# A change to a kernel

A Trainium2 kernel in Tile for eight cores. Each change is traced through the code before it is run; then its result is given, and at the end why.

## The inputs

From the reference program:

~~~python
D_MODEL = 1024
BATCH = 1
SEQ = 2048
DEPTH = 1
MIX_WIDTH = D_MODEL
CONV_WIDTH = MIX_WIDTH // 2
SSM_WIDTH = MIX_WIDTH - CONV_WIDTH
CONV_KERNEL = 31
SSM_GROUP = 16
SSM_GROUPS = SSM_WIDTH // SSM_GROUP
SSM_STATE = 64
IN_COLS = 2 * CONV_WIDTH + SSM_WIDTH
FFN_HIDDEN = ((8 * D_MODEL + 3 * 256 - 1) // (3 * 256)) * 256
DT_MIN = 1e-3
DT_MAX = 1e-1
NORM_EPS = 1e-6
kernel_name = "hybrid_conformer_s5_parallel_encoder"
~~~

The reference program's inputs, by name, type and shape, before any split over the cores:

~~~text
x: bfloat16 [1, 2048, 1024]
mix_norm_pre: bfloat16 [1, 1024]
mix_norm_post: bfloat16 [1, 1024]
w_in: bfloat16 [1, 1024, 1536]
conv_dw_w: bfloat16 [1, 31, 512]
conv_dw_b: bfloat16 [1, 512]
conv_ln_g: bfloat16 [1, 512]
conv_ln_b: bfloat16 [1, 512]
ssm_a_re: bfloat16 [1, 2, 32, 64]
ssm_a_im: bfloat16 [1, 2, 32, 64]
ssm_log_dt: bfloat16 [1, 2, 32]
ssm_b_re: bfloat16 [1, 2, 32, 64, 16]
ssm_b_im: bfloat16 [1, 2, 32, 64, 16]
ssm_c_re: bfloat16 [1, 2, 32, 16, 64]
ssm_c_im: bfloat16 [1, 2, 32, 16, 64]
ssm_d: bfloat16 [1, 512]
ssm_glu_w: bfloat16 [1, 512, 512]
ssm_glu_b: bfloat16 [1, 512]
w_out: bfloat16 [1, 1024, 1024]
ffn_norm_pre: bfloat16 [1, 1024]
ffn_norm_post: bfloat16 [1, 1024]
ffn_w_gate: bfloat16 [1, 1024, 2816]
ffn_w_up: bfloat16 [1, 1024, 2816]
ffn_w_down: bfloat16 [1, 2816, 1024]
~~~

## The kernel

This version passes the check below. Parts that the changes do not touch are left out, as marked.

~~~python
import contextlib
import numpy as np
import ml_dtypes
import concourse.bass as bass
import concourse.tile as tile
from concourse import mybir
from concourse.libnrt import PhysicalAddress, get_dma_mask_from_physical, logical_to_physical_core_id
F32 = mybir.dt.float32
BF16 = mybir.dt.bfloat16
ALU = mybir.AluOpType
ACTF = mybir.ActivationFunctionType
NB = 2
T = 8 * NB
NC = 2048 // T
NK = T + 1 + NC
EPS = 1e-6
TWO_PI = 2.0 * np.pi
SIN_SCALE = 6.283185
MAGIC = 1.5 * 2.0 ** 23
def input_shard_spec():
    return {}
def kernel(tc, ins, outs):
    nc = tc.nc
    out = outs[0]
    PE, DVE, ACT, POOL = nc.tensor, nc.vector, nc.scalar, nc.gpsimd
# ... lines 26 to 31 left out
    kk_np = np.tile(np.concatenate([np.arange(T + 1), T * np.arange(NC)]).astype(np.float32)[None], (128, 1))
    consts_np = np.concatenate([ident_np, mask8_np, shift_np, kk_np], axis=1).astype(ml_dtypes.bfloat16)
    NCON = consts_np.shape[1]
    consts_d = nc.inline_tensor(consts_np, name="consts_d")
    sync_dep = mybir.DependencyInfo(mybir.DependencyClass.Sync, mybir.DependencyReason.SCHED_ONLY)
    def after(load, inst):
        tc.add_manual_dep(load.ins, inst.ins.name, sync_dep, reason="keeps the DMA engines free for a send")
    with tc.sbuf_pool(name="sb", bufs=1) as sb, \
# ... lines 40 to 43 left out
        ea = early_stack.enter_context(tc.sbuf_pool(name="ea", bufs=1))
        def bank(dt=F32, cols=512):
            return psp.tile([128, cols], dt, name="ps", tag="ps")
        def slow(eng, out_, in_):
            return eng.dma_start(out=out_, in_=in_, allow_slow_non_contiguous=True)
        def chan_vec(name, n, behind=None):
            t_ = sb.tile([128, n], BF16, name="v_" + name)
            ld = slow(nc.sync, t_[:], ins[name][0].rearrange("(k p) -> p k", p=128))
            if behind is not None:
                after(ld, behind)
            return t_
        def chan_load(name, pat, behind):
            t_ = sb.tile([128, 4], BF16, name="v_" + name)
            after(slow(nc.sync, t_[:], ins[name][0].rearrange(pat, c=4)), behind)
            return t_
        QO, QN = 16, 48
        T0 = ea.tile([16, QN + 15, 8], BF16, name="T0")
        POOL.memset(T0[:], 0.0)
        pid = nc.sync.partition_id()
        mine = bass.ds(pid, 1)
        pid_g = POOL.partition_id()
        mine_g = bass.ds(pid_g, 1)
        consts = sb.tile([128, NCON], BF16, name="consts")
        nc.scalar.dma_start(out=consts[:], in_=consts_d[:])
        ident = consts[:, 0:128]
        mask8 = consts[:, 128:136]
        shift = consts[:, 136:488]
        kk = consts[:, 488:488 + NK]
        def taps_load(j):
            w_ = ins["conv_dw_w"][0].rearrange("k (a s h c) -> s h k a c", a=2, s=8, c=4)[mine]
            slow(nc.sync, T0[8 * j:8 * j + 8, QO - j:QO - j + 31, :].rearrange("h k (a c) -> h k a c", a=2),
                 w_.rearrange("o h k a c -> (o h) k a c"))
        ACT.preload_act_table_set("exp_and_others")
        X = sb.tile([128, 2, 1024], BF16, name="X")
        xv = ins["x"][0].rearrange("(t n r) d -> r n t d", t=2, n=128, r=8)
        for t in range(2):
            nc.sync.dma_start(out=X[:, t, :], in_=xv[mine, :, t, :].rearrange("o n d -> (o n) d"))
            taps_load(t)
        winv = ins["w_in"][0].rearrange("(k p) c -> p k c", p=128)
        win = {}
        def win_load(sec):
            win[sec] = ea.tile([128, 8, 512], BF16, name=f"win{sec}")
            for h in range(2 if sec else 1):
                ks = slice(4 * h, 4 * h + 4) if sec else slice(0, 8)
                nc.sync.dma_start(out=win[sec][:, ks], in_=winv[:, ks, sec:sec + 512])
        win_u = [ea.tile([128, 4, 512], BF16, name=f"win_u{i}") for i in range(2)]
        def win_u_load(i):
            nc.sync.dma_start(out=win_u[i][:], in_=winv[:, 4 * i:4 * i + 4, 1024:1536])
        a_raw = sb.tile([128, 2, 4], BF16, name="a_raw")
        ldt = sb.tile([128, 4], BF16, name="ldt")
        Bt = ea.tile([128, 2, 4, 16], BF16, name="Bt")
        Crow = ea.tile([128, 2, 64], BF16, name="Crow")
        v = ins["ssm_log_dt"][0].rearrange("d (cp c2 s) -> s c2 (d cp)", cp=2, c2=2)
        for c2 in range(2):
            slow(nc.sync, ldt[c2 * 64:(c2 + 1) * 64, :], v[mine, c2].to_broadcast([64, 4]))
        g_pre = chan_vec("mix_norm_pre", 8)
        win_u_load(0)
        win_u_load(1)
        for i, nm in enumerate(("ssm_a_re", "ssm_a_im")):
            v = ins[nm][0].rearrange("d (cp c2 s) p -> s c2 p (d cp)", cp=2, c2=2)
            for c2 in range(2):
                slow(POOL, a_raw[c2 * 64:(c2 + 1) * 64, i, :],
                     v[mine_g, c2].rearrange("o p x -> (o p) x"))
        half_pi = sb.tile([128, 1], F32, name="half_pi")
        POOL.memset(half_pi[:], float(np.pi / 2))
        mhalf = sb.tile([128, 2], F32, name="mhalf")
        POOL.memset(mhalf[:], -0.5)
        ones = sb.tile([128, 128], BF16, name="ones")
        POOL.memset(ones[:], 1.0 / 512)
        for i, nm in enumerate(("ssm_b_re", "ssm_b_im")):
            v = ins[nm][0].rearrange("d (cp c2 s) p h -> s c2 p (d cp) h", cp=2, c2=2)
            for c2 in range(2):
                slow(nc.sync, Bt[c2 * 64:(c2 + 1) * 64, i], v[mine, c2].rearrange("o p x h -> (o p) x h"))
        win_load(512)
        for i, nm in enumerate(("ssm_c_re", "ssm_c_im")):
            v = ins[nm][0].rearrange("d (g s) h p -> s (d g) h p", g=4)
            slow(nc.sync, Crow[:, i, :], v[mine].rearrange("o x h p -> (o x) h p"))
        dv = ins["ssm_d"][0].rearrange("(c s h) -> s h c", c=4, s=8)
        dc0 = sb.tile([16, 4], BF16, name="dc0")
        slow(nc.sync, dc0[:], dv[mine].rearrange("o h c -> (o h) c"))
        win_load(0)
        junk = sb.tile([128, 1024], BF16, name="junk")
        def rstd_of(ss, parts, eps, name):
            r = wk.tile([128, 1], F32, name="rs_" + name)
            m = wk.tile([128, 1], F32, name="rm_" + name)
            if parts == 2:
                DVE.scalar_tensor_tensor(out=m[:], in0=ss[:, 0:1], scalar=eps, in1=ss[:, 1:2],
                                         op0=ALU.add, op1=ALU.add)
            else:
                DVE.tensor_scalar(out=m[:], in0=ss[:, 0:1], scalar1=eps, scalar2=None, op0=ALU.add)
            POOL.tensor_tensor(out=r[:], in0=m[:], in1=mhalf[:, 0:1], op=ALU.pow)
            return r
        def square_sum(src, ss, i, j=0):
            ACT.activation(out=junk[:, j:j + src.shape[-1]], in_=src, func=ACTF.Square, scale=1.0 / 32,
                           accum_out=ss[:, i:i + 1])
        def diagonal(r):
            d = wk.tile([128, 128], BF16, name="dgx")
            DVE.tensor_scalar(out=d[:], in0=ident, scalar1=r[:, 0:1], scalar2=None, op0=ALU.mult)
            return d
        def transposed(xs, d):
            pt = (bank(), bank())
            for k in range(8):
                PE.matmul(pt[k // 4][:, k % 4 * 128:(k % 4 + 1) * 128], lhsT=xs[:, k * 128:(k + 1) * 128], rhs=d[:],
                          start=True, stop=True)
            return pt
        def evacuate_v(pt, dst, t, g):
            DVE.tensor_tensor(out=dst[:, 0:4, t * 128:(t + 1) * 128],
                              in0=pt[0][:, 0:512].rearrange("p (k n) -> p k n", k=4),
                              in1=g[:, 0:4].unsqueeze(2).to_broadcast([128, 4, 128]), op=ALU.mult)
        def evacuate_a(pt, dst, t, gf):
            for k in range(4, 8):
                ACT.activation(out=dst[:, k, t * 128:(t + 1) * 128], in_=pt[1][:, (k - 4) * 128:(k - 3) * 128],
                               func=ACTF.Copy, scale=gf[:, k:k + 1])
        def evacuate(pt, dst, t, g, gf):
            evacuate_v(pt, dst, t, g)
            evacuate_a(pt, dst, t, gf)
        def warm(n):
            wb = bank()
            for _ in range(n):
                PE.matmul(wb[:], lhsT=ident, rhs=consts[:, 0:512], start=True, stop=True)
        tqp = bank()
        warm(2)
        for s in range(8):
            lo, hi = (0, QN) if s == 0 else (max(0, QO - 1 - 2 * s), QO + 31 - 2 * s)
            PE.matmul(tqp[:, 8 * lo:8 * hi], lhsT=shift[0:16, 112 - 16 * s:240 - 16 * s],
                      rhs=T0[:, 2 * s + lo:2 * s + hi, :].rearrange("p q e -> p (q e)"),
                      start=(s == 0), stop=(s == 7), skip_group_check=True)
        Tq = ea.tile([128, QN, 8], BF16, name="Tq")
        gpre_f = sb.tile([128, 8], F32, name="gpre_f")
        hT = ea.tile([128, 8, 256], BF16, name="hT")
        sqs = [sb.tile([128, 2], F32, name=f"sqx{t}") for t in range(2)]
        npar = [0]
        def par(n=4, nm=None):
            npar[0] += 1
            return sb.tile([128, n], F32, name=nm or f"par{npar[0]}")
        def tt(o, a, b, op, eng=DVE):
            eng.tensor_tensor(out=o, in0=a, in1=b, op=op)
        def ts(o, a, s1, s2, o0, o1=None, eng=DVE):
            if o1 is None:
                eng.tensor_scalar(out=o, in0=a, scalar1=s1, scalar2=None, op0=o0)
            else:
                eng.tensor_scalar(out=o, in0=a, scalar1=s1, scalar2=s2, op0=o0, op1=o1)
        are, aim = a_raw[:, 0, :], a_raw[:, 1, :]
        xr, th, trn, rnd, fr, afr, sh, ch, lm, tmp, den = (par() for _ in range(11))
        mag = ea.tile([128, 4, T + 1], F32, name="mag")
        ang = ea.tile([128, 4, NK], F32, name="ang")
        angr = ea.tile([128, 4, NK], F32, name="angr")
        absa = ea.tile([128, 4, NK], F32, name="absa")
        Sn = ea.tile([128, 4, T + 1], F32, name="Sn")
        Cs = ea.tile([128, 4, T + 1], F32, name="Cs")
        Cb = ea.tile([128, 4, NC], BF16, name="Cb")
        S2 = ea.tile([128, 4, 2, NC], BF16, name="S2")
        kb = lambda a, b: kk[:, a:b].unsqueeze(1).to_broadcast([128, 4, b - a])
        pb = lambda v, n: v[:].unsqueeze(2).to_broadcast([128, 4, n])
        K1 = slice(0, T + 1)
        K2 = slice(T + 1, NK)
        dt_ = sb.tile([128, 4], F32, name="dt_")
        rst = []
        junk_v = sb.tile([128, 512], BF16, name="junk_v")
        dgs, pts = [], []
        for t in range(2):
            square_sum(X[:, t, 0:512], sqs[t], 0)
            DVE.scalar_tensor_tensor(out=junk_v[:], in0=X[:, t, 512:1024], scalar=1.0 / 1024, in1=X[:, t, 512:1024],
                                     op0=ALU.mult, op1=ALU.mult, accum_out=sqs[t][:, 1:2])
            rst.append(rstd_of(sqs[t], 2, EPS, "n"))
        ACT.activation(out=dt_[:], in_=ldt[:], func=ACTF.Exp)
        dgs.append(diagonal(rst[0]))
        tt(xr[:], are, dt_[:], ALU.mult)
        tt(trn[:], aim, dt_[:], ALU.mult)
        tt(mag[:], kb(0, T + 1), pb(xr, T + 1), ALU.mult)
        ACT.activation(out=th[:], in_=xr[:], func=ACTF.Tanh, scale=0.5)
        ACT.activation(out=mag[:], in_=mag[:], func=ACTF.Exp)
        ACT.copy(out=Tq[:].rearrange("p q e -> p (q e)"), in_=tqp[:, 0:8 * QN])
        ACT.preload_act_table_set("silu_and_others")
        ts(trn[:], trn[:], float(1.0 / TWO_PI), None, ALU.mult)
        dgs.append(diagonal(rst[1]))
        ts(rnd[:], trn[:], MAGIC, -MAGIC, ALU.add, ALU.add)
        DVE.tensor_copy(out=gpre_f[:], in_=g_pre[:])
        tt(fr[:], trn[:], rnd[:], ALU.subtract)
        tt(tmp[:], aim, aim, ALU.mult)
        tt(ang[:, :, K1], kb(0, T + 1), pb(fr, T + 1), ALU.mult)
        pts = [transposed(X[:, t, :], dgs[t]) for t in range(2)]
        evacuate_v(pts[0], hT, 0, g_pre)
        DVE.scalar_tensor_tensor(out=afr[:], in0=fr[:], scalar=-1.0, in1=fr[:], op0=ALU.mult, op1=ALU.max)
        evacuate_v(pts[1], hT, 1, g_pre)
        ts(angr[:, :, K1], ang[:, :, K1], MAGIC, -MAGIC, ALU.add, ALU.add)
        ts(den[:], th[:], -1.0, 1.0, ALU.mult, ALU.add)
        tt(ang[:, :, K1], ang[:, :, K1], angr[:, :, K1], ALU.subtract)
        DVE.reciprocal(out=den[:], in_=den[:])
        DVE.scalar_tensor_tensor(out=absa[:, :, K1], in0=ang[:, :, K1], scalar=-1.0, in1=ang[:, :, K1],
                                 op0=ALU.mult, op1=ALU.max)
        tt(lm[:], are, are, ALU.mult)
        uT = ea.tile([128, 4, 256], BF16, name="uT")
        cT = ea.tile([128, 4, 256], BF16, name="cT")
        U = ea.tile([128, 4, 256], BF16, name="U")
        Cc = ea.tile([128, 4, 256], BF16, name="Cc")
        ZS = ea.tile([128, 4, 256], BF16, name="ZS")
        CS = ea.tile([128, 4, 256], BF16, name="CS")
        Zr = ea.tile([128, 4, 256], BF16, name="Zr")
        Cr = ea.tile([128, 4, 256], BF16, name="Cr")
        A2A = "R (S h) c n -> S (R h) c n"
        def win_cols(k, sec, ct):
            if sec == 1024:
                return win_u[k // 4][:, k % 4, ct * 128:(ct + 1) * 128]
            return win[sec][:, k, :].rearrange("p (a q c) -> p a c q", a=2, c=4)[:, ct // 4, ct % 4]
        with tc.collective(replica_groups=groups, shared_outs=[U[:], Cc[:], Zr[:], Cr[:]], sems=4) as cc:
            s_u, s_c, s_z, s_k = cc.sems
            def exchange_halves(dst, src, sem):
                inc = 0
                for b in range(2):
                    r_ = slice(b * 64, b * 64 + 64)
                    inc += cc.remote_dma_broadcast_einops(dst[r_], src[r_], remote_sem=sem, rearrange=A2A, sizes={"h": 8})
                cc.wait_inc(sem, inc, acquire=[dst[:]])
                return cc.last_trigger
            def exchange(dst, src, sem):
                inc = cc.remote_dma_broadcast_einops(dst[:], src[:], remote_sem=sem, rearrange=A2A, sizes={"h": 16})
                cc.wait_inc(sem, inc, acquire=[dst[:]])
                return cc.last_trigger
            XS = ea.tile([128, 4, 2, NC + 2], BF16, name="XS")
            POOL.memset(XS[:, :, :, 0:1], 0.0)
            POOL.memset(XS[:, :, :, NC + 1:NC + 2], 0.0)
            CM = ea.tile([128, 8, 3, 16, 8], BF16, name="CM")
            def conv_matrix(e):
                w_ = Tq[:, :, e].rearrange("p (d t) -> p d t", t=16)[:, :, ::-1]
                POOL.tensor_tensor(out=CM[:, e], in0=w_.unsqueeze(3).to_broadcast([128, 3, 16, 8]),
                                   in1=mask8.unsqueeze(1).unsqueeze(1).to_broadcast([128, 3, 16, 8]), op=ALU.mult)
            tt(ang[:, :, K2], kb(T + 1, NK), pb(fr, NC), ALU.mult, POOL)
            ts(angr[:, :, K2], ang[:, :, K2], MAGIC, -MAGIC, ALU.add, ALU.add, POOL)
            ACT.activation(out=sh[:], in_=fr[:], func=ACTF.Sin, scale=SIN_SCALE / 2)
            ACT.activation(out=ch[:], in_=afr[:], func=ACTF.Sin, scale=-SIN_SCALE / 2, bias=half_pi[:])
            evacuate_a(pts[0], hT, 0, gpre_f)
            ACT.activation(out=Sn[:], in_=ang[:, :, K1], func=ACTF.Sin, scale=SIN_SCALE)
            ACT.activation(out=Cs[:], in_=absa[:, :, K1], func=ACTF.Sin, scale=-SIN_SCALE, bias=half_pi[:])
            evacuate_a(pts[1], hT, 1, gpre_f)
            Pr = ea.tile([128, 4, T + 1], F32, name="Pr")
            Pi = ea.tile([128, 4, T + 1], F32, name="Pi")
            E1, q1, q2, w1, w2 = par(), par(), par(), par(8), par(8)
            cq2 = sb.tile([128, 2, 4], F32, name="cq2")
# ... lines 282 to 287 left out
            DVE.reciprocal(out=lm[:], in_=lm[:])
            ts(tmp[:], q1[:], -1.0, 1.0, ALU.mult, ALU.add)
            DVE.scalar_tensor_tensor(out=sm, in0=E1[:], scalar=1.0, in1=q2[:], op0=ALU.add, op1=ALU.mult)
            tt(tmp[:], tmp[:], E1[:], ALU.mult)
# ... lines 292 to 301 left out
            PrE = ea.tile([128, 4, T + 1, 16], BF16, name="PrE")
            PiE = ea.tile([128, 4, T + 1, 16], BF16, name="PiE")
            bq = ea.tile([128, 4, 2, 2, 16], BF16, name="bq")
            bt = [ea.tile([128, 2, 4, 16], F32, name=f"bt{i}") for i in range(2)]
            for i, w_ in enumerate((w1v, w1v[:, ::-1])):
                tt(bt[i][:], Bt[:], w_.unsqueeze(3).to_broadcast([128, 2, 4, 16]), ALU.mult)
            tt(bq[:].rearrange("p x a b h -> p x (a b) h")[:, :, ::3], bt[0][:, 0].unsqueeze(2).to_broadcast([128, 4, 2, 16]),
               bt[0][:, 1].unsqueeze(2).to_broadcast([128, 4, 2, 16]), ALU.subtract)
            tt(bq[:, :, 0, 1], bt[1][:, 0], bt[1][:, 1], ALU.add)
            DVE.scalar_tensor_tensor(out=bq[:, :, 1, 0], in0=bt[1][:, 0], scalar=-1.0, in1=bt[1][:, 1], op0=ALU.mult, op1=ALU.subtract)
            def spread(d, P_, E_, copy):
                copy(out=E_[:, 2 * d:2 * d + 2], in_=P_[:, 2 * d:2 * d + 2].unsqueeze(3).to_broadcast([128, 2, T + 1, 16]))
            S5 = [128, 2, 2, T, 16]
            def product(o_, d, x, E_, q, w_, sel, eng=DVE):
                tt(o_[:, x], E_[:, 2 * d + x, sel].unsqueeze(1).to_broadcast([128, 2, T, 16]),
                   q[:, 2 * d + x, w_].unsqueeze(2).to_broadcast([128, 2, T, 16]), ALU.mult, eng)
            spread(0, Pr, PrE, ACT.copy)
            spread(0, Pi, PiE, ACT.copy)
            tt(ang[:, :, K2], ang[:, :, K2], angr[:, :, K2], ALU.subtract, POOL)
            spread(1, Pi, PiE, POOL.tensor_copy)
            tB1 = ea.tile(S5, BF16, name="tB1")
            product(tB1, 1, 0, PiE, bq, 1, slice(0, T), POOL)
            up_ = [bank() for _ in range(4)]
            def u_part(ct, ks, ts_=slice(0, 256)):
                for k in ks:
                    PE.matmul(up_[ct][:, ts_], lhsT=win_cols(k, 1024, ct), rhs=hT[:, k, ts_],
                              start=(k == 0 and ts_.start == 0), stop=(k == 7), skip_group_check=True)
            for ct in range(4):
                u_part(ct, range(4), slice(0, 128))
            for ct in range(4):
                u_part(ct, range(4), slice(128, 256))
            for ct in range(4):
                u_part(ct, range(4, 8))
            for ct in range(4):
                ACT.copy(out=uT[:, ct, :], in_=up_[ct][:, 0:256])
            t_u = exchange(U, uT, s_u)
            spread(1, Pr, PrE, POOL.tensor_copy)
            product(tB1, 1, 1, PiE, bq, 1, slice(0, T), POOL)
            gluw = ea.tile([128, 4, 512], BF16, name="gluw")
            wout = ea.tile([128, 8, 1024], BF16, name="wout")
            gpost = sb.tile([128, 1024], BF16, name="gpost")
            ld = nc.sync.dma_start(out=gluw[:], in_=ins["ssm_glu_w"][0].rearrange("(c q) j -> q c j", c=4))
            after(ld, t_u)
            ld = nc.sync.dma_start(out=wout[:, 0:4, :], in_=ins["w_out"][0, 0:512].rearrange("(q c) j -> q c j", c=4))
            after(ld, t_u)
            gf_pre = chan_vec("ffn_norm_pre", 8, t_u)
            cln_g, cln_b = chan_load("conv_ln_g", "(q c) -> q c", t_u), chan_load("conv_ln_b", "(q c) -> q c", t_u)
            glu_b = chan_load("ssm_glu_b", "(c q) -> q c", t_u)
            cbias = sb.tile([128, 4], BF16, name="cbias")
            v = ins["conv_dw_b"][0].rearrange("(a s h c) -> s a h c", a=2, s=8, c=4)
            for a in range(2):
                after(slow(nc.sync, cbias[a * 64:a * 64 + 64], v[mine, a].to_broadcast([8, 8, 4])), t_u)
            ld = nc.sync.dma_start(out=wout[:, 4:8, :], in_=ins["w_out"][0, 512:1024].rearrange("(c q) j -> q c j", c=4))
            after(ld, t_u)
            wgv = ins["ffn_w_gate"][0].rearrange("(k p) c -> p k c", p=128)
            wuv = ins["ffn_w_up"][0].rearrange("(k p) c -> p k c", p=128)
            wdv = ins["ffn_w_down"][0].rearrange("(k p) c -> p k c", p=128)
            HC = (5, 5, 6, 6)
            wgc, wuc = [None] * 4, [None] * 4
            def ffn_tiles(i, pool):
                c0, c1 = sum(HC[:i]) * 128, sum(HC[:i + 1]) * 128
                wgc[i] = pool.tile([128, 8, c1 - c0], BF16, name=f"wg{i}", tag=f"wg{i}")
                wuc[i] = pool.tile([128, 8, c1 - c0], BF16, name=f"wu{i}", tag=f"wu{i}")
            def ffn_load(i, which, ks=slice(0, 8), behind=None):
                c0, c1 = sum(HC[:i]) * 128, sum(HC[:i + 1]) * 128
                w_, v_ = (wgc, wgv) if which == 0 else (wuc, wuv)
                ld = nc.sync.dma_start(out=w_[i][:, ks], in_=v_[:, ks, c0:c1])
                if behind is not None:
                    after(ld, behind)
            GT, OT = ([ea.tile([128, 2, 2, T, 16], BF16, name=f"{nm}{d}") for d in range(2)] for nm in ("GT", "OT"))
            def table(dst, d, q, sel, op, eng=DVE, tB=None):
                tA = wk.tile(S5, BF16, name="tA")
                made = tB is not None
                tB = tB if made else wk.tile(S5, BF16, name="tB")
                for x in range(2):
                    product(tA, d, x, PrE, q, 0, sel, eng)
                    if not made:
                        product(tB, d, x, PiE, q, 1, sel, eng)
                tt(dst[d][:], tA[:], tB[:], op, eng)
            rev = slice(T - 1, None, -1)
            rr = ea.tile([128, 2, 2, 2, NC], F32, name="rr")
            G = [ea.tile([128, 2, NB, 128], BF16, name=f"G{x}") for x in range(4)]
            def g_part(x):
                p = bank(BF16, 2 * NB * 128)
                for ri in range(2):
                    for i in range(NB):
                        o = (ri * NB + i) * 128
                        PE.transpose(p[:, o:o + 128], GT[x // 2][:, x % 2, ri, 8 * i:8 * i + 8, :].rearrange("p k h -> p (k h)"), ident)
                ACT.copy(out=G[x][:].rearrange("p a b c -> p (a b c)"), in_=p[:])
            table(GT, 0, bq, rev, ALU.add)
            ACT.activation(out=S2[:, :, 0, :], in_=ang[:, :, K2], func=ACTF.Sin, scale=SIN_SCALE)
            table(GT, 1, bq, slice(0, T), ALU.add, tB=tB1)
            gp = [bank() for _ in range(4)]
            def gate(ct, j, sec, ks=range(8)):
                for k in ks:
                    for a in range(2):
                        o = j * 256 + a * 128
                        for b in range(2):
                            PE.matmul(gp[ct][b * 64:b * 64 + 64, o:o + 128], lhsT=win_cols(k, sec, 4 * a + ct),
                                      rhs=hT[:, k, b::2], start=(k == 0 and a == 0), stop=(k == 7), tile_position=(0, b * 64),
                                      skip_group_check=True)
            tgs = [None] * 4
            def gate_tanh(ct):
                tg = ea.tile([128, 256], F32, name=f"tg{ct}")
                ACT.activation(out=tg[:], in_=gp[ct][:, 0:256], func=ACTF.Tanh, scale=0.5)
                tgs[ct] = tg
            gate(0, 0, 512, range(4))
            gate(1, 0, 512, range(4))
            gate(0, 0, 512, range(4, 8))
            gate(1, 0, 512, range(4, 8))
            ACT.activation(out=absa[:, :, K2], in_=ang[:, :, K2], func=ACTF.Abs)
            ACT.activation(out=Cb[:], in_=absa[:, :, K2], func=ACTF.Sin, scale=-SIN_SCALE, bias=half_pi[:])
            ct_ps = bank(BF16, 256)
            for i in range(2):
                for c2 in range(2):
                    PE.transpose(ct_ps[c2 * 64:(c2 + 1) * 64, i * 128:(i + 1) * 128], Crow[:, i, :], ident,
                                 tile_position=(0, c2 * 64))
            cq = ea.tile([128, 4, 2, 2, 16], BF16, name="cq")
            ctv = ct_ps[:].rearrange("p (i x c h) -> p i x c h", i=2, x=4, c=2)
            for c2 in range(2):
                rows = slice(c2 * 64, (c2 + 1) * 64)
                ACT.copy(out=cq[rows, :, :, 0], in_=ctv[rows, :, :, c2].rearrange("p i x h -> p x i h"))
            ts(cq[:, :, 0, 1], cq[:, :, 1, 0], -1.0, None, ALU.mult, eng=POOL)
            POOL.tensor_copy(out=cq[:, :, 1, 1], in_=cq[:, :, 0, 0])
            Dd = ea.tile([16, 4, 16], BF16, name="Dd")
            POOL.tensor_tensor(out=Dd[:], in0=ident[0:16, 0:16].unsqueeze(1).to_broadcast([16, 4, 16]),
                               in1=dc0[:].unsqueeze(2).to_broadcast([16, 4, 16]), op=ALU.mult)
            g_part(0)
            g_part(1)
            gate(2, 0, 512, range(6))
            g_part(2)
            g_part(3)
            gate(2, 0, 512, range(6, 8))
            table(OT, 0, cq, slice(1, T + 1), ALU.subtract)
            ts(S2[:, :, 1, :], S2[:, :, 0, :], -1.0, None, ALU.mult)
            for cp in range(2):
                POOL.tensor_copy(out=rr[:, cp].rearrange("p d r m -> p d (r m)"),
                                 in_=mag[:, cp::2, T:T + 1].to_broadcast([128, 2, 2 * NC]))
            POOL.memset(rr[:, :, :, :, 0:1], 0.0)
            table(OT, 1, cq, slice(T, 0, -1), ALU.subtract, POOL)
            for ct in range(4):
                for a in range(2):
                    conv_matrix(4 * a + ct)
            Uv = U[:].rearrange("p c (m i) -> p c i m", i=NB)
            Vs = ea.tile([128, 2, 2, 2, NC], BF16, name="Vs")
            for cp in range(2):
                vb = bank()
                for d in range(2):
                    x = 2 * d + cp
                    for ri in range(2):
                        for c2 in range(2):
                            ct = 2 * cp + c2
# ... lines 454 to 458 left out
                for d in range(2):
                    vv = vb[:, 2 * d * NC:(2 * d + 2) * NC].rearrange("p (r m) -> p r m", r=2)
                    ACT.copy(out=Vs[:, cp, d], in_=vv if d == 0 else vv[:, :, ::-1])
            Vm = ea.tile([128, 2, 2, 2, NC], BF16, name="Vm")
            Vt = ea.tile([128, 2, 2, 2, NC], BF16, name="Vt")
            zz = ea.tile([128, 2, 2, 2, NC], BF16, name="zz")
            fl = lambda v_: v_.rearrange("p x r m -> p (x r m)")
            gate_tanh(0)
            gate_tanh(1)
            coef = [(Cb[:, cp::2].unsqueeze(2).to_broadcast([128, 2, 2, NC]), S2[:, cp::2]) for cp in range(2)]
            def demodulate(cp):
                tt(Vm[:, cp], Vs[:, cp], coef[cp][0], ALU.mult)
                tt(Vt[:, cp], Vs[:, cp, :, ::-1, :], coef[cp][1], ALU.mult)
                tt(Vm[:, cp], Vm[:, cp], Vt[:, cp], ALU.add)
            def scan(cp):
                DVE.tensor_tensor_scan(out=fl(zz[:, cp]), data0=fl(rr[:, cp]), data1=fl(Vm[:, cp]), initial=0.0,
                                       op0=ALU.mult, op1=ALU.add)
            def modulate(cp):
                tt(Vm[:, cp], zz[:, cp], coef[cp][0], ALU.mult)
                tt(Vt[:, cp], zz[:, cp, :, ::-1, :], coef[cp][1], ALU.mult)
                tt(XS[:, cp, :, 1:NC + 1], Vm[:, cp, 0], Vt[:, cp, 0], ALU.subtract)
                tt(XS[:, 2 + cp, :, NC:0:-1], Vm[:, cp, 1], Vt[:, cp, 1], ALU.subtract)
            lngf = sb.tile([128, 2, 4], F32, name="lngf")
            POOL.tensor_copy(out=lngf[:, 0], in_=cln_g[:])
            POOL.tensor_copy(out=lngf[:, 1], in_=cln_b[:])
            gbh = sb.tile([128, 4], F32, name="gbh")
            ts(gbh[:], glu_b[:], 0.5, None, ALU.mult, eng=POOL)
            gfpre_f = sb.tile([128, 8], F32, name="gfpre_f")
            POOL.tensor_copy(out=gfpre_f[:], in_=gf_pre[:])
            def value(ct):
                gate(ct, 1, 0)
            def gated(ct):
                DVE.scalar_tensor_tensor(out=cT[:, ct, :], in0=tgs[ct][:], scalar=1.0, in1=gp[ct][:, 256:512],
                                         op0=ALU.add, op1=ALU.mult)
            w = (NB - 1) * 128
            def m_part(cp):
                mp = [bank(), bank()]
                for d in range(2):
                    x = 2 * d + cp
                    gblk = slice(T - 8, T) if d == 0 else slice(0, 8)
                    oblk = slice(0, T - 8) if d == 0 else slice(8, T)
                    for ri in range(2):
                        for c2 in range(2):
# ... lines 502 to 504 left out
                for c2 in range(2):
                    ct = 2 * cp + c2
                    ACT.copy(out=M[:, ct, NB:, :].rearrange("p j c -> p (j c)"), in_=mp[c2][:, 0:w])
                    ACT.copy(out=M[:, ct, 0:NB - 1, :].rearrange("p j c -> p (j c)"), in_=mp[c2][:, w:2 * w])
            klp = [bank(), bank()]
            for c2 in range(2):
                PE.matmul(klp[c2][:, 0:32], lhsT=shift[0:16, 0:128], rhs=Dd[:, c2::2, :], start=True, stop=False, skip_group_check=True)
            for d in range(2):
                for ct in range(4):
                    x, c2 = 2 * d + ct // 2, ct % 2
                    pr = slice(c2 * 64, c2 * 64 + 64)
                    blk = slice(T - 8, T) if d == 0 else slice(0, 8)
                    o = x * 16
                    for ri in range(2):
                        PE.matmul(klp[c2][:, o:o + 16], lhsT=GT[d][pr, x % 2, ri, blk, :].rearrange("p k h -> p (k h)"),
                                  rhs=cq[pr, x, 0, ri, :], start=(ri == 0 and d == 1), stop=(ri == 1), skip_group_check=True)
            gate(3, 0, 512)
            value(0)
            KL = ea.tile([128, 2, 64], BF16, name="KL")
            klv = KL[:].rearrange("p d (cp c2 h) -> p c2 d cp h", cp=2, c2=2)
            for c2 in range(2):
                ACT.copy(out=klv[:, c2], in_=klp[c2][:, 0:64].rearrange("p (d cp h) -> p d cp h", d=2, cp=2))
            gate_tanh(2)
            gate_tanh(3)
            ACT.preload_act_table_set("gelu_apprx_tanh_and_others")
            value(1)
            value(2)
            m0p = bank()
            for t in range(8):
                o = slice(t * 64, t * 64 + 64)
                f0 = 112 + 16 * (7 - t)
                b0 = 112 - 16 * t
                PE.matmul(m0p[:, o], lhsT=shift[:, f0:f0 + 128], rhs=KL[:, 0, :], start=True, stop=False)
                PE.matmul(m0p[:, o], lhsT=shift[:, b0:b0 + 128], rhs=KL[:, 1, :], start=False, stop=True)
            M = ea.tile([128, 4, 2 * NB - 1, 128], BF16, name="M")
            ACT.copy(out=M[:, :, NB - 1, :].rearrange("p c (t h) -> p t c h", t=8),
                     in_=m0p[:].rearrange("p (t c h) -> p t c h", t=8, c=4))
            demodulate(0)
# ... lines 543 to 557 left out
            modulate(1)
            yp = [bank() for _ in range(4)]
            yv = [p[:, 0:256].rearrange("p (m i) -> p i m", i=NB) for p in yp]
            for ct in range(4):
                order = [0] + [j for j in range(-(NB - 1), NB) if j != 0]
                for j in order:
                    i0, i1 = max(0, -j), NB - max(0, j)
                    for i in range(i0, i1):
                        PE.matmul(yv[ct][:, i + j, :], lhsT=M[:, ct, j + NB - 1, :], rhs=Uv[:, ct, i, :],
                                  start=(j == 0 and i == 0), stop=False, skip_group_check=True)
            for cp in range(2):
                for d in range(2):
                    x = 2 * d + cp
                    off = 0 if d == 0 else 2
                    for ri in range(2):
                        for i in range(NB):
                            last = d == 1 and ri == 1 and i == NB - 1
                            for c2 in range(2):
                                pr = slice(c2 * 64, c2 * 64 + 64)
                                PE.matmul(yv[2 * cp + c2][:, i, :],
                                          lhsT=OT[d][pr, cp, ri, 8 * i:8 * i + 8, :].rearrange("p k h -> p (k h)"),
                                          rhs=XS[pr, x, ri, off:off + NC], start=False, stop=last, skip_group_check=True)
                for c2 in range(2):
                    ct = 2 * cp + c2
                    ACT.activation(out=ZS[:, ct, :], in_=yp[ct][:, 0:256], func=ACTF.Gelu_apprx_tanh)
            t_z = exchange(Zr, ZS, s_z)
            for ct in range(4):
                p = bank()
                for b in range(2):
                    for n_, d in enumerate((0, -1, 1)):
                        lo, hi = max(0, -d), 128 - max(0, d)
                        for a in range(2):
                            PE.matmul(p[a * 64:a * 64 + 64, b * 128 + lo:b * 128 + hi],
                                      lhsT=CM[:, 4 * a + ct, d + 1, 8 * b:8 * b + 8, :].rearrange("p t h -> p (t h)"),
                                      rhs=Cc[:, ct, a * 128 + lo + d:a * 128 + hi + d], start=(n_ == 0), stop=(n_ == 2),
                                      tile_position=(0, a * 64), skip_group_check=True)
                ACT.activation(out=CS[:, ct, :].rearrange("p (m b) -> p b m", b=2),
                               in_=p[:, 0:256].rearrange("p (b m) -> p b m", b=2), func=ACTF.Identity, scale=0.5, bias=cbias[:, ct:ct + 1])
            t_k = exchange_halves(Cr, CS, s_k)
            ffn_load(0, 0, behind=t_k)
            ld = nc.sync.dma_start(out=gpost[:], in_=ins["mix_norm_post"][0:1, :].to_broadcast([128, 1024]))
            after(ld, t_k)
            ffn_load(0, 1, slice(4, 8), t_k)
            ffn_load(0, 1, slice(0, 4), t_k)
            gfpp = {}
            for n in (64, 32):
                q = 128 // n
                gfpp[n] = sb.tile([128, 1024 // q], BF16, name=f"gfpp{n}")
# ... lines 606 to 611 left out
            xc = ea.tile([128, 4, 256], BF16, name="xc", tag="uT")
            sq = ea.tile([128, 4, 256], BF16, name="sq", tag="cT")
            Zh = ea.tile([128, 4, 256], BF16, name="Zh", tag="Vt")
            ts(Zh[:], Zr[:], 0.5, None, ALU.mult)
            mixs = ea.tile([128, 4, 256], BF16, name="mixs", tag="Cc")
            mixc = ea.tile([128, 4, 256], BF16, name="mixc", tag="U")
            def glu(jt):
                p = bank()
                for ct in range(4):
                    PE.matmul(p[:, 0:256], lhsT=gluw[:, ct, jt * 128:(jt + 1) * 128],
                              rhs=Zr[:, ct, :], start=(ct == 0), stop=(ct == 3))
                gth = ea.tile([128, 256], BF16, name=f"gth{jt}", tag=f"tg{jt}")
                ACT.activation(out=gth[:], in_=p[:, 0:256], func=ACTF.Tanh, scale=0.5, bias=gbh[:, jt:jt + 1])
                return gth
            def glu_mul(jt, gth):
                DVE.scalar_tensor_tensor(out=mixs[:, jt, :], in0=gth[:], scalar=1.0, in1=Zh[:, jt, :],
                                         op0=ALU.add, op1=ALU.mult)
            mo = [[bank() for _ in range(2)] for _ in range(2)]
            def wout_part(t, k0, k1, hfs=range(2)):
                for hf, k in [(hf, k) for hf in hfs for k in range(k0, k1)]:
                    mx = mixs if k < 4 else mixc
                    PE.matmul(mo[t][hf][:], lhsT=mx[:, k % 4, t * 128:(t + 1) * 128],
                              rhs=wout[:, (k + 4) % 8, hf * 512:(hf + 1) * 512], start=(k == 0), stop=(k == 7))
            mups, vaps, lrps, vrs = ([None] * 2 for _ in range(4))
            tok = [slice(0, 128), slice(128, 256)]
            def mean(t):
                mups[t] = bank()
                for ct in range(4):
                    PE.matmul(mups[t][:, 0:128], lhsT=ones[:], rhs=Cr[:, ct, tok[t]], start=(ct == 0), stop=(ct == 3))
            def centre(t):
                mu = wk.tile([128, 128], BF16, name="mu")
                DVE.tensor_copy(out=mu[:], in_=mups[t][:, 0:128])
                tt(xc[:, :, tok[t]], Cr[:, :, tok[t]], mu[:].unsqueeze(1).to_broadcast([128, 4, 128]), ALU.subtract)
            def squares(t):
                tt(sq[:, :, tok[t]], xc[:, :, tok[t]], xc[:, :, tok[t]], ALU.mult)
            def variance(t):
                vaps[t] = bank()
                for ct in range(4):
                    PE.matmul(vaps[t][:, 0:1], lhsT=sq[:, ct, tok[t]], rhs=ones[:, 0:1], start=(ct == 0), stop=(ct == 3))
                va = wk.tile([128, 1], F32, name="va")
                vrs[t] = wk.tile([128, 1], BF16, name="vr")
                ts(va[:], vaps[t][:, 0:1], EPS, None, ALU.add)
                POOL.tensor_tensor(out=vrs[t][:], in0=va[:], in1=mhalf[:, 0:1], op=ALU.pow)
# ... lines 655 to 668 left out
            def columns_x():
                pt = bank()
                for k in range(4, 8):
                    PE.matmul(pt[:, (k - 4) * 128:(k - 3) * 128], lhsT=X[:, 0, k * 128:(k + 1) * 128],
                              rhs=ident, start=(k == 4), stop=False, skip_group_check=True)
                return pt
            def columns_m(pt):
                d = diagonal(r1[0])
                for k in range(4, 8):
                    PE.matmul(pt[:, (k - 4) * 128:(k - 3) * 128], lhsT=gpb[0][:, k * 128:(k + 1) * 128],
                              rhs=d[:], start=False, stop=(k == 7), skip_group_check=True)
            def half_residual(t, hf):
                DVE.scalar_tensor_tensor(out=X1[:, t, HS[hf]], in0=gpb[t][:, HS[hf]], scalar=r1[t][:, 0:1],
                                         in1=X[:, t, HS[hf]], op0=ALU.mult, op1=ALU.add)
            def columns(t, ks):
                pt = bank(BF16, 1024)
                for k in ks:
                    PE.transpose(pt[:, k % 4 * 128:(k % 4 + 1) * 128], X1[:, t, k * 128:(k + 1) * 128], ident)
                return pt
            def gained(t):
                for hf in range(2):
                    square_sum(mo[t][hf][:], sums[t][0], hf, hf * 512)
                DVE.tensor_tensor(out=gpb[t][:, HS[0]], in0=mo[t][0][:], in1=gpost[:, HS[0]], op=ALU.mult)
                r1[t] = rstd_of(sums[t][0], 2, EPS, "p")
                DVE.tensor_tensor(out=gpb[t][:, HS[1]], in0=mo[t][1][:], in1=gpost[:, HS[1]], op=ALU.mult)
# ... lines 694 to 718 left out
            HS = [slice(0, 512), slice(512, 1024)]
            sums = [[wk.tile([128, 2], F32, name=nm) for nm in ("pss", "ssn")] for t in range(2)]
            X1 = sb.tile([128, 2, 1024], BF16, name="X1")
            gpb = [sb.tile([128, 1024], BF16, name=f"gpb{t}") for t in range(2)]
# ... lines 723 to 734 left out
        wd = la.tile([128, 22, 1024], BF16, name="wd")
        for i in range(2):
            nc.sync.dma_start(out=wd[:, i * 11:(i + 1) * 11, :], in_=wdv[:, i * 11:(i + 1) * 11, :])
        NS = 5
        hid = la.tile([128, 22, 256], BF16, name="hid")
        hps = {}
        def up_gate(ht, ns):
            p = hps.setdefault(ht, None) or bank()
            hps[ht] = p
            ci = next(i for i in range(4) if ht < sum(HC[:i + 1]))
            ho = ht - sum(HC[:ci])
            for j, w_ in enumerate((wgc[ci], wuc[ci])):
                for k in range(8):
                    PE.matmul(p[:, j * 256 + ns.start:j * 256 + ns.stop], lhsT=w_[:, k, ho * 128:(ho + 1) * 128],
                              rhs=h2T[:, k, ns], start=(k == 0), stop=(k == 7))
        def hidden(ht):
            p = hps[ht]
            sg = wk.tile([128, 256], F32, name="sg")
            DVE.tensor_tensor(out=sg[:], in0=p[:, 0:256], in1=R2[:], op=ALU.mult)
            ACT.activation(out=sg[:], in_=sg[:], func=ACTF.Silu)
            DVE.tensor_tensor(out=hid[:, ht, :], in0=sg[:], in1=p[:, 256:512], op=ALU.mult)
        h2T = la.tile([128, 8, 256], BF16, name="h2T")
        def residual_squares(t):
            for hf in range(2):
                square_sum(X1[:, t, HS[hf]], sums[t][1], hf, hf * 512)
# ... lines 760 to 766 left out
        def up_gate_k(ht, k):
            for jj, w_ in enumerate((wgc[0], wuc[0])):
                PE.matmul(hps[ht][:, jj * 256:jj * 256 + 128], lhsT=w_[:, k, ht * 128:(ht + 1) * 128],
                          rhs=h2T[:, k, 0:128], start=(k == 4 and jj == 0), stop=(k == 3), skip_group_check=True)
# ... lines 771 to 783 left out
        ones_1 = la.tile([128, 128], BF16, name="ones_1")
        POOL.memset(ones_1[:], 1.0)
        R2 = la.tile([128, 256], F32, name="R2")
        dg = [[la.tile([128, 128], BF16, name=f"dg{t}{i}") for i in range(2)] for t in range(2)]
        r2c = la.tile([128, 2], F32, name="r2c")
# ... lines 789 to 794 left out
        def row_scales():
            rb = bank()
            for t in range(2):
                for i in range(2):
                    PE.matmul(rb[:, t * 128:(t + 1) * 128], lhsT=ones_1[:], rhs=dg[t][i][:], start=(i == 0), stop=(i == 1))
            ACT.copy(out=R2[:], in_=rb[:, 0:256])
# ... lines 801 to 809 left out
        eps_t = sb.tile([128, 1], F32, name="eps_t")
        POOL.memset(eps_t[:], EPS)
        pairs = {}
        for n in (64, 32):
            q = 128 // n
            pairs[n] = sb.tile([128, 128], BF16, name=f"pairs{n}")
# ... lines 816 to 820 left out
        pairs_f = sb.tile([128, 128], F32, name="pairs_f")
        POOL.tensor_copy(out=pairs_f[:], in_=pairs[32][:])
        pieces = [(0, 64), (64, 64), (128, 64), (192, 32), (224, 32)]
        NP = len(pieces)
        X1p = [la.tile([128, 8 * n], BF16, name=f"X1p{b}") for b, (_, n) in enumerate(pieces)]
        r2p = la.tile([128, NP], F32, name="r2p")
# ... lines 827 to 832 left out
        r2q = la.tile([128, NP], F32, name="r2q")
        POOL.tensor_tensor(out=r2q[:], in0=r2p[:], in1=r2p[:], op=ALU.mult)
        finp = [la.tile([128, 8 * n], BF16, name=f"finp{b}") for b, (_, n) in enumerate(pieces)]
        everyp = [sb.tile([128, 8, 8 * n] if b + 1 < NP else [128, 2, 1024], BF16, name=f"everyp{b}", tag=("wg0", "wu0", "wg1", "wu1", "everyp4")[b])
                  for b, (_, n) in enumerate(pieces)]
        with tc.collective(replica_groups=groups, shared_outs=[e_[:] for e_ in everyp], sems=2 * NP) as cc:
            def to_root(dst, src, sems, rows=None):
                for arm in tc.SwitchCoreId([mybir.EngineType.Pool], n=128):
                    rank = arm.logical % 8
# ... lines 842 to 853 left out
                    if rank == 0:
                        for i in range(2):
                            cc.wait_inc(sems[i], len(moves) * sum(m_.bit_count() for m_ in masks[4 * i:4 * i + 4]),
                                        acquire=[dst[:, 4 * i:4 * i + 4, :] if rows is None else dst[:, i, :]])
            def down(b, ks):
                t0, n = pieces[b]
                for k in ks:
                    for c in range(128 // n):
                        PE.matmul(fps[b][c * n:(c + 1) * n, 0:8 * n], lhsT=hid[:, k, t0:t0 + n],
                                  rhs=wd[:, k, c * 8 * n:(c + 1) * 8 * n], start=(k == 0), stop=(k == 21),
                                  tile_position=(0, c * n))
# ... lines 865 to 883 left out
            for b, (t0, n) in enumerate(pieces):
                fp = fps[b][:, 0:8 * n]
                ssp = wk.tile([128, 1], F32, name="ssp")
                square_sum(fp, ssp, 0)
                halves = [ssp]
                if b + 1 < NP:
                    halves = [wk.tile([128, 1], BF16, name=f"half{i}") for i in range(2)]
# ... lines 891 to 898 left out
                rmp = wk.tile([128, 1], F32, name="rmp")
                rp = wk.tile([128, 1], F32, name="rp")
                ACT.activation(out=rmp[:], in_=sp_[:, 0:1], func=ACTF.Sqrt, scale=r2q[:, b:b + 1], bias=eps_t[:])
                tpp = la.tile([128, 512], F32, name="tpp", bufs=2)
# ... lines 903 to 915 left out
~~~

## The check

Each version is built for the chip and then run in the instruction-level simulator with its race detector on. The run must end, and the outputs must be finite and agree with the reference within bounds. A version can fail by a data race, a semaphore race, a deadlock, NaN or inf, wrong values, a read of memory that it has not written, or a refusal by the build. The simulator fills memory that was never written with NaN and refuses most reads of bytes that still belong to an earlier tile. Tile gives a tile its slot at its first write; tiles of one tag take their slots in the order in which the code first writes them, while other ready work may be reordered; a deadlock over slots is found when the kernel is built.

## Change 1, to the kernel above

~~~diff
--- before.py
+++ after.py
@@ -57,7 +57,7 @@
             after(slow(nc.sync, t_[:], ins[name][0].rearrange(pat, c=4)), behind)
             return t_
         QO, QN = 16, 48
-        T0 = ea.tile([16, QN + 15, 8], BF16, name="T0")
+        T0 = ea.tile([64, QN + 8, 8], BF16, name="T0")
         POOL.memset(T0[:], 0.0)
         pid = nc.sync.partition_id()
         mine = bass.ds(pid, 1)
@@ -78,14 +78,15 @@
         xv = ins["x"][0].rearrange("(t n r) d -> r n t d", t=2, n=128, r=8)
         for t in range(2):
             nc.sync.dma_start(out=X[:, t, :], in_=xv[mine, :, t, :].rearrange("o n d -> (o n) d"))
-            taps_load(t)
         winv = ins["w_in"][0].rearrange("(k p) c -> p k c", p=128)
         win = {}
-        def win_load(sec):
+        def win_load(sec, parts=2):
             win[sec] = ea.tile([128, 8, 512], BF16, name=f"win{sec}")
-            for h in range(2 if sec else 1):
-                ks = slice(4 * h, 4 * h + 4) if sec else slice(0, 8)
-                nc.sync.dma_start(out=win[sec][:, ks], in_=winv[:, ks, sec:sec + 512])
+            for h in range(parts):
+                win_half(sec, h)
+        def win_half(sec, h):
+            ks = slice(4 * h, 4 * h + 4)
+            return nc.sync.dma_start(out=win[sec][:, ks], in_=winv[:, ks, sec:sec + 512])
         win_u = [ea.tile([128, 4, 512], BF16, name=f"win_u{i}") for i in range(2)]
         def win_u_load(i):
             nc.sync.dma_start(out=win_u[i][:], in_=winv[:, 4 * i:4 * i + 4, 1024:1536])
@@ -108,6 +109,8 @@
         POOL.memset(half_pi[:], float(np.pi / 2))
         mhalf = sb.tile([128, 2], F32, name="mhalf")
         POOL.memset(mhalf[:], -0.5)
+        mask8f = sb.tile([128, 8], F32, name="mask8f")
+        POOL.tensor_copy(out=mask8f[:], in_=mask8)
         ones = sb.tile([128, 128], BF16, name="ones")
         POOL.memset(ones[:], 1.0 / 512)
         for i, nm in enumerate(("ssm_b_re", "ssm_b_im")):
@@ -121,7 +124,9 @@
         dv = ins["ssm_d"][0].rearrange("(c s h) -> s h c", c=4, s=8)
         dc0 = sb.tile([16, 4], BF16, name="dc0")
         slow(nc.sync, dc0[:], dv[mine].rearrange("o h c -> (o h) c"))
-        win_load(0)
+        for j in range(8):
+            taps_load(j)
+        win_load(0, 1)
         junk = sb.tile([128, 1024], BF16, name="junk")
         def rstd_of(ss, parts, eps, name):
             r = wk.tile([128, 1], F32, name="rs_" + name)
@@ -161,13 +166,7 @@
             wb = bank()
             for _ in range(n):
                 PE.matmul(wb[:], lhsT=ident, rhs=consts[:, 0:512], start=True, stop=True)
-        tqp = bank()
-        warm(2)
-        for s in range(8):
-            lo, hi = (0, QN) if s == 0 else (max(0, QO - 1 - 2 * s), QO + 31 - 2 * s)
-            PE.matmul(tqp[:, 8 * lo:8 * hi], lhsT=shift[0:16, 112 - 16 * s:240 - 16 * s],
-                      rhs=T0[:, 2 * s + lo:2 * s + hi, :].rearrange("p q e -> p (q e)"),
-                      start=(s == 0), stop=(s == 7), skip_group_check=True)
+        warm(7)
         Tq = ea.tile([128, QN, 8], BF16, name="Tq")
         gpre_f = sb.tile([128, 8], F32, name="gpre_f")
         hT = ea.tile([128, 8, 256], BF16, name="hT")
@@ -213,7 +212,6 @@
         tt(mag[:], kb(0, T + 1), pb(xr, T + 1), ALU.mult)
         ACT.activation(out=th[:], in_=xr[:], func=ACTF.Tanh, scale=0.5)
         ACT.activation(out=mag[:], in_=mag[:], func=ACTF.Exp)
-        ACT.copy(out=Tq[:].rearrange("p q e -> p (q e)"), in_=tqp[:, 0:8 * QN])
         ACT.preload_act_table_set("silu_and_others")
         ts(trn[:], trn[:], float(1.0 / TWO_PI), None, ALU.mult)
         dgs.append(diagonal(rst[1]))
@@ -335,6 +333,7 @@
             for ct in range(4):
                 ACT.copy(out=uT[:, ct, :], in_=up_[ct][:, 0:256])
             t_u = exchange(U, uT, s_u)
+            after(win_half(0, 1), t_u)
             spread(1, Pr, PrE, POOL.tensor_copy)
             product(tB1, 1, 1, PiE, bq, 1, slice(0, T), POOL)
             gluw = ea.tile([128, 4, 512], BF16, name="gluw")
@@ -410,6 +409,7 @@
             gate(0, 0, 512, range(4, 8))
             gate(1, 0, 512, range(4, 8))
             ACT.activation(out=absa[:, :, K2], in_=ang[:, :, K2], func=ACTF.Abs)
+            ACT.activation(out=S2[:, :, 1, :], in_=ang[:, :, K2], func=ACTF.Sin, scale=-SIN_SCALE)
             ACT.activation(out=Cb[:], in_=absa[:, :, K2], func=ACTF.Sin, scale=-SIN_SCALE, bias=half_pi[:])
             ct_ps = bank(BF16, 256)
             for i in range(2):
@@ -433,15 +433,11 @@
             g_part(3)
             gate(2, 0, 512, range(6, 8))
             table(OT, 0, cq, slice(1, T + 1), ALU.subtract)
-            ts(S2[:, :, 1, :], S2[:, :, 0, :], -1.0, None, ALU.mult)
             for cp in range(2):
                 POOL.tensor_copy(out=rr[:, cp].rearrange("p d r m -> p d (r m)"),
                                  in_=mag[:, cp::2, T:T + 1].to_broadcast([128, 2, 2 * NC]))
             POOL.memset(rr[:, :, :, :, 0:1], 0.0)
             table(OT, 1, cq, slice(T, 0, -1), ALU.subtract, POOL)
-            for ct in range(4):
-                for a in range(2):
-                    conv_matrix(4 * a + ct)
             Uv = U[:].rearrange("p c (m i) -> p c i m", i=NB)
             Vs = ea.tile([128, 2, 2, 2, NC], BF16, name="Vs")
             for cp in range(2):
@@ -518,6 +514,12 @@
                     for ri in range(2):
                         PE.matmul(klp[c2][:, o:o + 16], lhsT=GT[d][pr, x % 2, ri, blk, :].rearrange("p k h -> p (k h)"),
                                   rhs=cq[pr, x, 0, ri, :], start=(ri == 0 and d == 1), stop=(ri == 1), skip_group_check=True)
+            tqp = bank()
+            for s2 in range(2):
+                lo, hi = (0, QN) if s2 == 0 else (QO - 15, QO + 23)
+                PE.matmul(tqp[:, 8 * lo:8 * hi], lhsT=shift[0:64, 112 - 64 * s2:240 - 64 * s2],
+                          rhs=T0[:, 8 * s2 + lo:8 * s2 + hi, :].rearrange("p q e -> p (q e)"),
+                          start=(s2 == 0), stop=(s2 == 1), skip_group_check=True)
             gate(3, 0, 512)
             value(0)
             KL = ea.tile([128, 2, 64], BF16, name="KL")
@@ -525,8 +527,14 @@
             for c2 in range(2):
                 ACT.copy(out=klv[:, c2], in_=klp[c2][:, 0:64].rearrange("p (d cp h) -> p d cp h", d=2, cp=2))
             gate_tanh(2)
+            ACT.copy(out=Tq[:].rearrange("p q e -> p (q e)"), in_=tqp[:, 0:8 * QN])
+            for e in (0, 4, 1, 2, 3):
+                conv_matrix(e)
             gate_tanh(3)
             ACT.preload_act_table_set("gelu_apprx_tanh_and_others")
+            for h in range(8):
+                w_ = Tq[:, :, 5:8].rearrange("p (d t) e -> p e d t", t=16)[:, :, :, ::-1]
+                ACT.activation(out=CM[:, 5:8, :, :, h], in_=w_, func=ACTF.Copy, scale=mask8f[:, h:h + 1])
             value(1)
             value(2)
             m0p = bank()
~~~

### Trace

1. The hunks in order.
   - `T0` goes from `[16, 63, 8]` to `[64, 56, 8]`.
   - `taps_load` leaves the x loop. `win_load` takes `parts`, and `win_half` is split out of it and returns the DMA.
   - `mask8f`, F32 `[128, 8]`, is copied from `mask8` on Pool.
   - Eight `taps_load` calls come after `dc0`, then `win_load(0, 1)`.
   - The early `tqp` bank with its eight matmuls goes, and `warm(2)` becomes `warm(7)`.
   - The early `Tq` copy goes.
   - `after(win_half(0, 1), t_u)` is added.
   - `S2[:, :, 1, :]` comes from an ACT Sin, and the DVE negation goes.
   - The loop of eight `conv_matrix` calls goes.
   - `tqp` comes back after the klp matmuls as two matmuls.
   - The `Tq` copy, five `conv_matrix` calls and eight ACT writes into `CM[:, 5:8]` come around `gate_tanh(3)`.

2. `T0` writes: `T0[8*j:8*j+8, QO - j:QO - j + 31, :]`.
   - j=0 gives rows 0–7, columns 16–46. j=3 gives rows 24–31, columns 13–43. j=7 gives rows 56–63, columns 9–39.
   - All lie inside 64 × 56, and the rows are disjoint. The rest is zero from `POOL.memset(T0[:], 0.0)`, which precedes the loads in the code, so the overlap of whole tile and slice is a tracked dependence.
   - Per partition the tile shrinks from 63·16 = 1008 to 56·16 = 896 bytes.

3. Do two matmuls build the same `Tq` as eight did?
   - The old form sent row p of T0 to output row p + 16s through `shift[0:16, 112 - 16*s:240 - 16*s]`, so `shift[p, c]` is one at c = p + 112 for those rows. The constant's definition is left out, but m0p uses all 128 rows in slices from 0 to 224, 352 columns in all, consistent with one shifted diagonal.
   - For s2=0 the slice 112:240 sends p to p. For s2=1 the slice 48:176 sends p to p + 64.
   - T0 row 8j+h, column q+8·s2 holds tap q + 8·s2 − 16 + j. Output row 8r+h with r = 8·s2 + j therefore holds tap q − 16 + r. The old code had r = 2s + j and the same tap.
   - Checks: r=0 is s2=0, j=0; r=9 is s2=1, j=1; r=15 is s2=1, j=7. All sixteen groups match.

4. Do the column bounds drop taps, or leave the T0 tile?
   - s2=0 reads columns 0–47 of 56.
   - s2=1 has lo=1, hi=39, reading T0 columns 9–46. The nonzero columns over j=0..7 are 9–46 exactly.
   - The first matmul has `start=True` over 384 columns and all 128 output partitions. The Trainium skill's PSUM page says this clears the bank's bits and then sets them on the columns written; the second, over columns 8–311, adds. Its zeros on rows 0–63 are harmless.
   - 384 fp32 columns are 1536 bytes, within a 2 KiB bank. Both operands start at partition 0 with 64 rows.

5. Can the moved bank starve the `ps` tag?
   - At `tqp`, the gate banks gp0–gp2 are held and klp holds two. `tqp` makes six, gp3 seven, and m0p eight, even with nothing released. Each NeuronCore has eight banks; the pool's bufs line is left out.
   - Should a bank need to come back, the KL copies wait only for the klp matmuls, and the `Tq` copy only for the two tqp matmuls. None waits for m0p.
   - ACT order is KL, `gate_tanh(2)`, `Tq`, `gate_tanh(3)`; PE order is klp, tqp, gate(3), value(0). gp2 is complete at `gate(2, 0, 512, range(6, 8))`, earlier. No edge points backward, so no cycle shows.
   - `warm(7)` repeats complete writes of one bank that nobody reads.

6. Is the second half of `win[0]` present before it is read?
   - `win_load(0, 1)` writes k 0–3. `win_half(0, 1)` writes k 4–7 after `t_u`, under the same `win[0]`.
   - Gates with sec 512 read `win[512]`, which `win_load(512)` still fills in two halves. Printed reads of sec 0 come from `value`, first called after klp, later in the code than both DMAs.
   - `win_half` is bound before the first call of `win_load`, and returns the object that `after` takes.
   - `t_u` rests on `uT`, which rests on `win_u` and `hT`, not on `win[0]`. The edge closes no loop.

7. Does Sin with a negative scale give the old S2 row?
   - The input is `ang[:, :, K2]` after the Pool subtraction of the rounded value, so it lies in about [−0.5, 0.5]; times ±6.283185 the argument stays within π. Sine is odd, so −sin results, as the negation gave.
   - It sits beside the Cb Sin, with no preload between the silu set and it. The printed readers, `demodulate` and `modulate` through `coef`, are later.
   - `ang` is read only; `absa` takes the Abs output separately.

8. CM coverage. Pool writes e = 0, 4, 1, 2, 3; ACT writes 5, 6, 7 for h = 0..7. All eight planes and all eight h are filled, on disjoint bytes.
   - `w_` is `[128, 3, 3, 16]` over e, d, reversed t: CM[p, e, d, t, h] = Tq[p, 16d + 15 − t, e]·mask[p, h], which is `conv_matrix`'s formula. The output slice is also `[128, 3, 3, 16]`.
   - h=0 uses `mask8f[:, 0:1]`, h=3 column 3, h=7 column 7.

9. Are these ACT operands legal, and is the mask ready?
   - Tq and CM are SBUF with three free dimensions. The ScalarE page allows scale as a per-partition pointer, here F32, and says that copy is in every table set, so the gelu preload before them does no harm.
   - `mask8f` is written by `POOL.tensor_copy` from `consts`, after the consts DMA in the code, and is 32 bytes per partition. All accesses are on tiles and carry tracked dependences.
   - The `Tq` copy precedes every `conv_matrix` and every ACT read, so no reader is left ahead of the moved writer. The convolution's reads of CM come after `t_z`, later than all writes.

10. Could Pool now block an exchange for ever? Its conv work waits for the `Tq` copy, hence for klp, GT, cq and T0, and in PE order for U from the other cores. U's sends come before all of this on each core and do not wait for CM. The c exchange lies in left-out lines; the printed producers of cT are gates, not CM.

11. No fault survives in the printed lines. The riskiest new access is the read of `T0` through the 64-row shift; it closes with `112 - 64 * s2` matched against `QO - j`, and the bounds 9–46. The residual risk is the left-out pool sizes and lines 543–557. The forecast is that the version passes.

Verdict before the run: it passes the check (chance of passing: 88 in 100).

### Result

The version passed the check.

## Why change 1 passed

A near version read memory that it had not written, or went out of bounds:

~~~text
concourse.bass_interp.WorkerFailure: Worker process crashed during simulation: 2 (exit code 1), 4 (exit code 1), 5 (exit code 1), 7 (exit code 1), 8 (exit code 1)
Worker 2 raised RuntimeError: Attempt to read data for sbuf tensor Tq_174 (id: 24) accessed memory that's uninitialized
(The other workers' errors are in this exception's `raised`, and on stderr.)
~~~

From that version to this one:

~~~diff
--- before.py
+++ after.py
@@ -439,6 +439,4 @@
             POOL.memset(rr[:, :, :, :, 0:1], 0.0)
             table(OT, 1, cq, slice(T, 0, -1), ALU.subtract, POOL)
-            for e in (0, 4, 1, 2, 3):
-                conv_matrix(e)
             Uv = U[:].rearrange("p c (m i) -> p c i m", i=NB)
             Vs = ea.tile([128, 2, 2, 2, NC], BF16, name="Vs")
@@ -531,4 +529,6 @@
             gate_tanh(2)
             ACT.copy(out=Tq[:].rearrange("p q e -> p (q e)"), in_=tqp[:, 0:8 * QN])
+            for e in (0, 4, 1, 2, 3):
+                conv_matrix(e)
             gate_tanh(3)
             ACT.preload_act_table_set("gelu_apprx_tanh_and_others")
~~~

The likeliest place to break was the moved writer of `Tq`. Its copy out of `tqp` left the early part of the kernel and now stands after `gate_tanh(2)`, so every reader of `Tq` has to stand behind it in the code. Tile derives dependences from the order in which accesses are traced: a read that is traced before any write of those bytes has no writer to wait for.

In this version `for e in (0, 4, 1, 2, 3): conv_matrix(e)` comes directly after `ACT.copy(out=Tq[:].rearrange("p q e -> p (q e)"), in_=tqp[:, 0:8 * QN])`, and the eight ACT writes of `CM[:, 5:8]` follow. All eight planes therefore read a written `Tq`.

The near version kept the five `conv_matrix` calls after `table(OT, 1, cq, slice(T, 0, -1), ALU.subtract, POOL)`, ahead of that copy. `conv_matrix` reads `Tq[:, :, e]`, and the run stopped with "sbuf tensor Tq_174 (id: 24) accessed memory that's uninitialized". The message names the tensor, not the instruction; the moved calls are the only difference between the two versions. In the original kernel the calls stood at the same place safely, because the copy of `Tq` came much earlier, after the Exp of `mag`.

The trace in hindsight. The forecast was right. Step 9 decided it: "The `Tq` copy precedes every `conv_matrix` and every ACT read", which is exactly the line order that the near version broke. Steps 2 to 4 hold on recount: 896 bytes against 1008, T0 columns 9–46, 384 columns making 1536 bytes. No step that bears on the verdict is false, but two are loose. Step 5's "even with nothing released" counts only the banks it names and takes earlier ones, such as `vb`, as already copied out. The three free dimensions in step 9 are those of the two access patterns; the tile `Tq` has two and `CM` has four. Step 5 rested on a left-out pool size, step 3 on the left-out definition of `shift`, step 10 on left-out lines of the c exchange; the pass settles these for the simulator. The riskiest access named in step 11 was the 64-row shift, while the near version failed at the `Tq` order. No chip run of either version is shown.

To carry over. When a change moves the only write of a tile later in the code, list every read of that tile and check that each is traced after the new write, including calls to helpers defined earlier.
